# A change to a kernel

A Trainium2 kernel in raw Bass. Each change is traced through the code before it is run; then its result is given, and at the end why.

## The inputs

From the reference program:

~~~python
D_MODEL = 1024
BATCH = 1
SEQ = 1024
DEPTH = 1
GLA_HEADS = 4
GLA_DK = D_MODEL // 16
GLA_DV = D_MODEL // 8
GLA_RANK = 16
GLA_GATE_NORM = 16.0
ML_HEADS = 4
ML_DK = D_MODEL // 16
ML_DV = D_MODEL // 8
ML_CONV = 4
S5_GROUP = 16
S5_WIDTH = D_MODEL // 2
S5_GROUPS = S5_WIDTH // S5_GROUP
S5_STATE = 64
S5_DT_MIN = 0.001
S5_DT_MAX = 0.1
CHUNK = 64
FFN_HIDDEN = ((8 * D_MODEL + 767) // 768) * 256
N_BRANCH = 3
RMS_EPS = 1e-6
IN_SIZES = (
    GLA_HEADS * GLA_DK,
    GLA_HEADS * GLA_DK,
    GLA_HEADS * GLA_DV,
    GLA_RANK,
    GLA_HEADS * GLA_DV,
    ML_HEADS * ML_DK,
    ML_HEADS * ML_DK,
    ML_HEADS * ML_DV,
    ML_HEADS,
    ML_HEADS,
    ML_HEADS * ML_DV,
    S5_WIDTH,
    N_BRANCH * D_MODEL,
)
IN_DIM = sum(IN_SIZES)
DEPTH_2 = 2
MEM_LEN = 256
HEAD_DIM = 64
N_MIX_HEADS = D_MODEL // HEAD_DIM
N_MEM_HEADS = 4
N_TOK_HEADS = N_MIX_HEADS - N_MEM_HEADS
TOK_WIDTH = N_TOK_HEADS * HEAD_DIM
MEM_WIDTH = N_MEM_HEADS * HEAD_DIM
Q_LORA = 384
def setup_inputs(seed=0):
    out = dict(first_inputs(seed))
    for name, value in second_inputs(seed + 1).items():
        if name != "x":
            out[name + "_2"] = value
    return out
def setup_inputs(seed=0):
    import zlib
    import numpy as np
    out = dict(_drawn_inputs(seed))
    spreads = {}
    factors = {'ml_conv_b': 6.677,
     'ml_i_b': 7.322,
     's5_lam_re': 200.0,
     's5_glu_b': 8.0,
     'branch_gate_b': 8.0,
     'mla_q_norm_2': 8.0,
     'mla_kv_norm_2': 8.0,
     'lru_conv_b_2': 20.096,
     'lru_b_rgate_2': 64.0,
     'lru_b_igate_2': 56.961,
     'ln_g_2': 40.268,
     'ln_b_2': 21.52}
    for name, (base, spread) in spreads.items():
        noise = np.random.default_rng([zlib.crc32(name.encode()), seed]).standard_normal(out[name].shape)
        drawn = base * np.exp(spread * noise) if base else spread * noise
        out[name] = jnp.asarray(drawn.astype(out[name].dtype))
    for name, factor in factors.items():
        out[name] = (out[name] * factor).astype(out[name].dtype)
    return out
~~~

## The kernel

This version passes the check below. Parts that the changes do not touch are left out, as marked.

~~~python
import math
from contextlib import ExitStack
import numpy as np
import concourse.bass as bass
from concourse import mybir
F32 = mybir.dt.float32
F32R = mybir.dt.float32r
I32 = mybir.dt.int32
ACT = mybir.ActivationFunctionType
ALU = mybir.AluOpType
AX = mybir.AxisListType
P = 128
D = 1024
T = 1024
DT = D // P
HALF = 512
CH = T // P
RING = 4
# ... lines 19 to 22 left out
SLOT = 8
STEPS = 8
HEADS = 4
DK = 64
FFN = 2816
FT = FFN // P
# ... lines 29 to 32 left out
EPS = 1e-6
# ... lines 34 to 39 left out
    at = 0
# ... lines 41 to 51 left out
def _constants():
    at = 0
# ... lines 54 to 56 left out
        at += n
# ... lines 58 to 65 stand in the diff
    def loop(self, i, per):
        self.i, self.per, self.k = i, per, 0
    def __call__(self, ins):
        self.k += 1
        ins.then_inc(self.count.sem, 1)
# ... lines 71 to 73 left out
        self.eng.wait_ge(self.count.sem, value)
    def close(self, iters=1):
        if self.i is not None:
            assert self.k == self.per, (self.k, self.per)
        self.count.n += self.k * iters
class Part:
    def __init__(self, sp=None, pe=None, act=None, dve=None, pool=None):
        self.sp, self.pe, self.act, self.dve, self.pool = sp, pe, act, dve, pool
# ... lines 82 to 85 left out
        first = min(waiting, key=lambda w: w[:2])
        yield first[0]
        at = next(first[2], None)
# ... lines 89 to 94 left out
    for _ in ordered(*programs):
        pass
MM = 0.231
def build(nc, a):
    ctx = ExitStack()
    with ctx:
        names = {}
        spans = []
        def sb_in(scope, name, shape, dt=F32, high=False):
# ... lines 104 to 115 left out
        def sb(name, shape, dt=F32):
# ... lines 117 to 124 stand in the diff
        w_hi = sb("w_hi", [P, RING, SLOT, P], F32R)
        w_lo = sb("w_lo", [P, RING, SLOT, P], F32R)
        vec = sb("vec", [P, NVEC])
        cst = sb("cst", [P, NCONST])
        mod = sb("mod", [P, 48])
        fold = sb("fold", [P, 32])
        act0 = sb("act0", [P, 8])
        def V(name, j=0, n=1):
            at = VEC[name][0]
            return vec[:, at + j:at + j + n]
        def C(name, lo=0, hi=None):
            at, n = CONST[name]
            return cst[:, at + lo:at + (n if hi is None else hi)]
        ident, ones = C("ident"), C("ones")
# ... lines 139 to 142 left out
        act_free = sem("act_free")
# ... lines 144 to 148 left out
        loaded = sem("loaded")
        stored = sem("stored")
# ... lines 151 to 154 left out
        free = {"act": act_free, "dve": dve_free}
# ... lines 156 to 180 left out
        def three(w, x, out, start, stop, cols=None):
# ... lines 182 to 187 left out
        def linear(nm, kt, rhs, plan, emit, own=None, ntok=T, split_to=None, aside=None,
                   aside_act=None):
            ktp = kt
            U = len(plan)
# ... lines 192 to 290 left out
                def _(act):
                    if aside_act is not None:
                        aside_act(act)
                    evacuate("act", act)
                @block.vector
                def _(dve):
                    if aside is not None:
                        aside(dve)
                    evacuate("dve", dve)
# ... lines 300 to 324 left out
        def token_major(chunks, cols, kt, lhs, dest, aside=None, aside_act=None):
# ... lines 326 to 331 left out
                def _(sp):
                    feed_raw(sp, None, s0, slots)
# ... lines 334 to 367 left out
                def _(pool):
                    for sl in range(slots):
                        rest_of_slot(pool, None, s0 + sl + RING, slots)
            pe_done.n += slots - 1 + chunks
            stream["slot"] += slots
        squared, sum_ready, pool_sum = sem("squared"), sem("sum_ready"), sem("pool_sum")
# ... lines 374 to 380 stand in the diff
            tail = [n - 2, n - 1] if joint and n >= 6 else []
            head = [t for t in range(n) if t not in tail]
            pool_squares = tail if not center else []
            with ExitStack() as scope:
                sq = sb_in(scope, "norm_sq", [P, n if joint else 2, T])
# ... lines 386 to 403 left out
                def diagonal(g, column):
# ... lines 405 to 410 stand in the diff
                            pe.wait_ge(sum_ready.sem, b_sum + 1)
                            narrow(sq[:, 0], 0, 7)
                            pe.wait_ge(diag_ready.sem, b_diag + 1)
                            spread(0, 2)
                        if joint:
                            pe.wait_ge(sum_ready.sem, b_sum + first + 1)
# ... lines 417 to 540 left out
                def _(sp):
                    together([p.sp(sp) for p in parts if p.sp])
                @block.tensor
                def _(pe):
                    together([p.pe(pe) for p in parts if p.pe])
                @block.scalar
                def _(act):
                    link = Link(act, act_own)
                    together([p.act(act, link) for p in parts if p.act])
                    link.close()
                @block.vector
                def _(dve):
                    link = Link(dve, dve_own)
                    together([p.dve(dve, link) for p in parts if p.dve])
                    link.close()
                @block.gpsimd
                def _(pool):
                    link = Link(pool, pool_own)
                    together([p.pool(pool, link) for p in parts if p.pool])
                    link.close()
        class Outbox:
            def __init__(self, scope, name, n):
                self.tile, self.n, self.used = sb_in(scope, name, [P, n, T]), n, 0
                self.sems = [sem(f"{name}_{j}") for j in range(n)]
# ... lines 565 to 572 left out
                    def _(sp):
                        for count in self.sems:
                            sp.wait_ge(count.sem, count.n)
# ... lines 576 to 586 left out
        PAIRS = ((4, 5), (6, 7))
        def claim(banks, e, value):
            before = {}
            for b in banks:
                if b in bank_free:
# ... lines 592 to 640 stand in the diff
                todo = [(event, 0, job) for job, event in job_at.items() if plan[job[0]] == e]
                if e == "act":
                    todo += [(event, 1, sl) for sl, event in slot_at.items()]
                def program(eng, link):
                    for event, kind, job in sorted(todo):
                        yield time_of[event] + 0.1 + 0.1 * kind
                        eng.wait_ge(pe_done.sem, base + event)
                        if kind:
# ... lines 649 to 661 stand in the diff
                return program
            def on_pool(pool, link):
                for sl in range(slots):
                    yield time_of[slot_at[sl]] + 1.4
                    rest_of_slot(pool, None, s0 + sl + RING, slots)
# ... lines 667 to 681 stand in the diff
            step = 3 * MM * pace
            jobs = []
# ... lines 684 to 728 left out
            def on_pool(pool, link):
                for sl in range(RING):
                    yield slot_time(sl) + 1.4
                    rest_of_slot(pool, None, s0 + sl + RING, RING)
            fetch = prefetch(s0, RING, [slot_time(sl) for sl in range(RING)])
            def stores(sp):
                for c in range(0, CH, 2):
                    yield time_of(c + 1) + 1.5
                    for j in jobs[c:c + 2]:
                        sp.wait_ge(free[j[2]].sem, j[3])
                    sp.dma_start(store[1](c // 2), jobs[c][4][0]).then_inc(jobs[c][4][1], 16)
            def on_sp(sp):
                return ordered(fetch(sp), stores(sp)) if store else fetch(sp)
            part = Part(on_sp, on_pe, takes("act"), takes("dve"), on_pool)
# ... lines 743 to 748 stand in the diff
                @block.scalar
                def _(act):
                    for t in range(n):
# ... lines 752 to 756 left out
                        nc.scalar.activation(parts[0][:, t], src(t), ACT.Copy).then_inc(act_out.sem, 1)
                def rest(eng, vec_eng, t):
                    eng.wait_ge(act_out.sem, b_act + t + 1)
# ... lines 760 to 768 left out
                def _(pool):
                    for t in range(1, n, 2):
                        rest(pool, nc.gpsimd, t)
# ... lines 772 to 779 left out
                def _(sp):
                    sp.dma_start(dst, src).then_inc(loaded.sem, 16)
                    loaded.n += 16
                    sp.wait_ge(loaded.sem, loaded.n)
# ... lines 784 to 790 left out
        def finish(count):
            with nc.Block() as block:
                @block.sync
                def _(sp):
                    sp.wait_ge(count.sem, count.n)
        x0_scope = ctx.enter_context(ExitStack())
        x0 = sb_in(x0_scope, "x0", [P, DT, T], high=True)
        h_scope = ctx.enter_context(ExitStack())
# ... lines 799 to 836 left out
            def _(pool):
                for n in range(RING):
                    rest_of_slot(pool, None, n, 0)
# ... lines 840 to 875 left out
        H = split_in(h_scope, "h", DT)
# ... lines 877 to 879 left out
        def moving(parts):
            return lambda u, k, h: tuple(x[:, k, h * HALF:(h + 1) * HALF] for x in parts)
        def by_chunk(parts):
            return lambda k, c: tuple(x[:, k, c * P:(c + 1) * P] for x in parts)
        from_h = moving(H)
        def copy_to(dest):
            def emit(e, link, m, u, src, i):
                if e == "act":
                    return nc.scalar.activation(dest(m), src, ACT.Copy)
                return nc.vector.tensor_copy(dest(m), src)
            return emit
        def act_to(dest, func, bias=None, scale=1.0):
            def emit(e, link, m, u, src, i):
                return nc.scalar.activation(dest(m), src, func, bias=bias(m) if bias else 0.0, scale=scale)
# ... lines 894 to 913 left out
                def _(dve):
                    nc.vector.memset(raw[:, :, 0:3], 0.0)
# ... lines 916 to 923 left out
            def emit(e, link, m, cols, tile, src):
                return nc.scalar.activation(tile, src, ACT.Sigmoid, bias=V("gate_b", 8 * b + m))
# ... lines 926 to 928 left out
        def merge_part(at, n, b, parts, scope, outbox, banks, pace=1.0, split_to=None):
# ... lines 930 to 985 left out
        with ExitStack() as s2:
# ... lines 987 to 992 left out
            begin([(loaded, a2[:], a["gla_a2"]), (loaded, masks[:], a["masks"])])
# ... lines 994 to 1000 stand in the diff
                return v[:, :, 1 << lev:], v[:, :, :1 << lev]
            def packed(ap, lev):
                return ap.rearrange("p (b j) -> p b j", j=1 << lev)
            def emit(e, link, m, cols, tile, src):
# ... lines 1005 to 1013 left out
            def scores():
# ... lines 1015 to 1088 left out
                def on_dve(dve, link):
# ... lines 1090 to 1124 left out
                    for lev in range(8):
# ... lines 1126 to 1145 left out
                        if lev < 7:
                            for c4 in quads:
# ... lines 1148 to 1156 left out
                                ins.then_inc(qe_s.sem, 1)
                return Part(None, on_pe, on_act, on_dve, on_pool)
            def rows(sp):
                yield heads_in.end + 3.0
                sp.wait_ge(free["act"].sem, small_in)
                for j in range(2):
                    sp.dma_start(rows_out[j], small[32 + 32 * j:36 + 32 * j]).then_inc(rows_written.sem, 16)
# ... lines 1164 to 1169 stand in the diff
        with ExitStack() as s2:
# ... lines 1171 to 1173 left out
            st = sb_in(s2, "gla_stat", [P, 2, HEADS * CH])
# ... lines 1175 to 1186 left out
            def emit(e, c, src):
                return nc.scalar.activation(v[:, c], src, ACT.Copy) if e == "act" else nc.vector.tensor_copy(v[:, c], src)
# ... lines 1189 to 1191 left out
            def outputs():
# ... lines 1193 to 1278 left out
                def on_dve(dve, link):
# ... lines 1280 to 1309 left out
                    def diagonal(h):
                        if h >= 2:
                            dve.wait_ge(spread_t.sem, h - 1)
                        nc.vector.tensor_tensor(dg[:, h % 2], ident.unsqueeze(1).broadcast_to([P, CH, P]),
                                                st[:, 1, h * CH:(h + 1) * CH].unsqueeze(2).broadcast_to([P, CH, P]),
                                                ALU.mult).then_inc(diag_s.sem, 1)
                    for h in range(HEADS + 1):
# ... lines 1317 to 1319 left out
                        if h:
                            dve.wait_ge(spread_t.sem, h)
                            nc.vector.scalar_tensor_tensor(Y[:, h - 1], Y[:, h - 1], V("gla_norm_w", h - 1),
                                                           pair[(h - 1) % 2], ALU.mult, ALU.mult
# ... lines 1324 to 1329 stand in the diff
        ml_qk_out = nc.dram_tensor("ml_qk_out", (P, 4, T), F32, kind="Internal").ap()
        s5_u_out = nc.dram_tensor("s5_u_out", (P, 4, T), F32, kind="Internal").ap()
        with ExitStack() as s2:
# ... lines 1333 to 1336 left out
            gated_s, hi_s, part_s = sem("gla_gated"), sem("gla_hi"), sem("gla_lo")
            conv_s, silu_s = sem("ml_conv"), sem("ml_silu")
            def emit(e, link, m, cols, tile, src):
                if m >= 2:
                    link.eng.wait_ge(gated_s.sem, m - 1)
                return nc.scalar.activation(gr[:, m % 2, cols], src, ACT.Silu)
# ... lines 1343 to 1360 left out
            def emit(e, link, m, cols, tile, src):
                if m >= 2:
                    link.eng.wait_ge(conv_s.sem, m - 1)
                return nc.scalar.activation(raw[:, m % 2, 3:3 + T], src, ACT.Copy)
# ... lines 1365 to 1398 left out
            def emit(e, link, m, cols, tile, src):
                return nc.scalar.activation(by_step(tile), by_block(src), ACT.Copy)
# ... lines 1401 to 1418 left out
        def merge(b, g, merged, parts, split=None):
# ... lines 1420 to 1426 left out
        spilled = nc.dram_tensor("spilled_sum", (P, DT, T), F32, kind="Internal").ap()
# ... lines 1428 to 1706 left out
            def emit(e, tile, src):
                return nc.scalar.activation(tile, src, ACT.Copy) if e == "act" else nc.vector.tensor_copy(tile, src)
            values = dense_tokens(0.0, by_chunk(H), emit, (6, 7), 1.45, (outbox, lambda j: ml_v_out[:, 2 * j:2 * j + 2].rearrange("p c d -> p (c d)")))
            gating_ = gate_to_memory(values.end, 2, outbox, (6, 7), 1.45)
            def emit(e, link, m, cols, tile, src):
                return nc.scalar.activation(tile, src, ACT.Sigmoid)
# ... lines 1713 to 1720 left out
            def _(act):
                for t in range(4):
                    nc.scalar.activation(by_block(Y[:, t]), by_step(u_[:, t]), ACT.Gelu_apprx_tanh)
# ... lines 1724 to 1736 left out
        with ExitStack() as scope:
# ... lines 1738 to 1757 left out
            with ExitStack() as s2:
# ... lines 1759 to 1790 left out
                with nc.Block() as block:
# ... lines 1792 to 1895 left out
                    def _(pe):
# ... lines 1897 to 1973 left out
                        for h in heads:
                            if h >= 2:
                                pe.wait_ge(y_s.sem, h - 1)
                            spread(pair[h % 2], rx, h, inv_t)
        mp_scope = ctx.enter_context(ExitStack())
        MP = split_in(mp_scope, "merged_parts", DT)
        with ExitStack() as scope:
            YP = split_in(scope, "y_parts", 4)
            with ExitStack() as s2:
                og = sb_in(s2, "ml_gate", [P, 4, T])
                begin([(loaded, og[:], ml_og_out)])
                finish(loaded)
# ... lines 1986 to 2019 stand in the diff
            hs = tuple(sb_in(scope, f"hid_{part}", [P, RING, HALF], F32R) for part in ("hi", "lo"))
            s0, base, b_dve, b_act = stream["slot"], pe_done.n, dve_out.n, act_out.n
            b_free = {e: free[e].n for e in free}
            ends = {"act": (0, 2, 4, 6), "dve": (1, 3, 5, 7)}
# ... lines 2024 to 2026 left out
                def _(sp):
                    feed_raw(sp, None, s0, 2 * FT)
# ... lines 2029 to 2054 left out
                def _(pool):
                    for j in range(2 * FT):
                        rest_of_slot(pool, None, s0 + j + RING, 0)
# ... lines 2058 to 2091 left out
        def attention(iters, U, dq, keys_n, scale, q_of, k_of, v_of, out_of, sfx, rounded, project=None):
# ... lines 2093 to 2123 left out
            J = len(jobs)
# ... lines 2125 to 2142 left out
            with ExitStack() as scope:
# ... lines 2144 to 2153 left out
                with nc.Block() as block:
                    if causal:
                        @block.sync
                        def _(sp):
                            looped(sp, lambda i: feed_raw(sp, i, s0, U))
                        @block.gpsimd
                        def _(pool):
                            looped(pool, lambda i: [rest_of_slot(pool, i, s0 + u + RING, U) for u in range(U)])
                    @block.tensor
                    def _(pe):
                        def body(i):
# ... lines 2165 to 2192 left out
                            def maxima(u, b):
# ... lines 2194 to 2197 left out
                                if causal:
                                    n_keys = (b + 1) * P
                                    for lo in range(0, n_keys, HALF):
                                        hi = min(lo + HALF, n_keys)
# ... lines 2202 to 2209 stand in the diff
                                            o[:, j * MEM:(j + 1) * MEM],
# ... lines 2211 to 2364 left out
                    def _(dve):
                        nc.vector.memset(km[64:65], 1.0)
                        nc.vector.memset(vm[:], 1.0)
# ... lines 2368 to 2384 left out
                    def _(dve):
                        for u in (1, 3):
                            nc.vector.tensor_copy(qr[:, u], qm[0:64, u])
# ... lines 2388 to 2393 left out
        def close_layer(layer, Z, z_scope, g, x, split=None):
            with ExitStack() as s2:
                ZP = split_in(s2, "z_parts", DT)
                split_block(DT, lambda t: Z[:, t], ZP, mul=lambda t: g[:, t])
                def emit(e, link, m, u, src, i):
                    return nc.vector.scalar_tensor_tensor(x[:, m], x[:, m], ALPHA, src, ALU.mult, ALU.add)
                finish(loaded)
# ... lines 2401 to 2407 stand in the diff
        up = slice(64, 128)
        rope_scope = ctx.enter_context(ExitStack())
# ... lines 2410 to 2415 left out
        with ExitStack() as scope:
# ... lines 2417 to 2478 left out
            vh = sb_in(scope, "vh", [P, 2, CH, P])
# ... lines 2480 to 2488 stand in the diff
                n = s0 + u
# ... lines 2490 to 2519 left out
        X3 = sb_in(x3_scope, "x3", [P, DT, T])
        h_scope = ctx.enter_context(ExitStack())
# ... lines 2522 to 2525 left out
        H = split_in(h_scope, "h", DT, high=True)
        from_h = moving(H)
# ... lines 2528 to 2532 left out
        with ExitStack() as scope:
# ... lines 2534 to 2580 left out
            with nc.Block() as block:
# ... lines 2582 to 2605 left out
                def _(act):
# ... lines 2607 to 2614 left out
                    for t in range(6):
                        act.wait_ge(dve_out.sem, b_dve + 8 + t)
                        nc.scalar.activation(th[:, t], th[:, t], ACT.Sqrt, scale=-1.0).then_inc(act_out.sem, 1)
# ... lines 2618 to 2620 left out
        x3_scope = ctx.enter_context(ExitStack())
# ... lines 2622 to 2633 stand in the diff
    out = np.zeros((ktp or kt, P, P), np.float32)
    out[:kt, :, at:at + m] = w.reshape(kt, P, m)
# ... lines 2636 to 2656 left out
    at, parts = 0, []
# ... lines 2658 to 2704 left out
        at, n = VEC[name]
# ... lines 2706 to 2726 left out
        at, n = CONST[name]
# ... lines 2728 to 2780 left out
~~~

## The check

Each version is built for the chip and then run in the instruction-level simulator with its race detector on. The run must end, and the outputs must be finite and agree with the reference within bounds. A version can fail by a data race, a semaphore race, a deadlock, NaN or inf, wrong values, a read of memory that it has not written, or a refusal by the build. The simulator fills memory that was never written with NaN and refuses most reads of bytes that still belong to an earlier tile. The race detector takes semaphore waits and drains, with what follows from them, as order. Queue order serves between TensorE's matmuls and transposes, except in the row-tile case below; on another engine it does not order a compute instruction's write after an earlier compute instruction's read, whatever the distance. It also counts as data races, when nothing orders them, two engines on one PSUM bank and 32-partition quadrant, reads included; two matmuls from different row tiles of one tiling mode into one bank and quadrant; and two Pool instructions in which different Q7 cores both read or both write the same 16 partitions, the cores being counted from each operand's start partition. A wait on an engine's compute instruction covers its earlier compute instructions. Most reads of SBUF or PSUM bytes last written under another tensor's name are refused, padding included.

## Change 1, to the kernel above

~~~diff
--- before.py
+++ after.py
@@ -58,8 +58,10 @@
     return at
 NCONST = _constants()
 class Count:
-    def __init__(self, sem):
-        self.sem, self.n = sem, 0
+    def __init__(self, sem, n=0):
+        self.sem, self.n = sem, n
+    def at(self, k):
+        return self.sem, self.n + k
 class Link:
     def __init__(self, eng, count):
         self.eng, self.count, self.k, self.i, self.per = eng, count, 0, None, 0
@@ -117,8 +119,14 @@
             return sb_in(ctx, name, shape, dt)
         def split_in(scope, name, n, cols=T, high=False):
             return tuple(sb_in(scope, f"{name}_{part}", [P, n, cols], F32R, high) for part in ("hi", "lo"))
+        spare = []
         def sem(name):
             return Count(ctx.enter_context(nc.semaphore(name)))
+        def sem_again(name):
+            return spare.pop(0) if spare else sem(name)
+        def over(counts):
+            for count, times in counts:
+                spare.append(Count(count.sem, count.n + times))
         ps = ctx.enter_context(nc.psum_tensor("ps", [P, 8, HALF], F32))
         pair = [ps[:, 2 * p:2 * p + 2, :].rearrange("p a n -> p (a n)") for p in range(4)]
         raw_w = sb("raw_w", [P, RAW, SLOT * P])
@@ -374,7 +382,7 @@
         centered, stat_ready, root_ready = sem("centered"), sem("stat_ready"), sem("root_ready")
         diag_ready, scaled, hi_ready = sem("diag_ready"), sem("scaled"), sem("hi_ready")
         def norm(src, n, groups, width, scale, out=None, bias=None, residual=None, gate=None, center=False,
-                 split=None, kept=0):
+                 split=None, kept=0, store=None):
             out = out or src
             joint = groups == 1
             assert joint or groups == n
@@ -405,6 +413,14 @@
                     return nc.vector.tensor_tensor(dg[:, g], ident.unsqueeze(1).broadcast_to([P, CH, P]),
                                                    column.unsqueeze(2).broadcast_to([P, CH, P]), ALU.mult)
                 with nc.Block() as block:
+                    @block.sync
+                    def _(sp):
+                        if store is not None:
+                            for t in range(n):
+                                sp.wait_ge(hi_ready.sem, b_hi + t + 1)
+                                sp.dma_start(store[:, t], out(t)).then_inc(stored.sem, 16)
+                            stored.n += 16 * n
+                            sp.wait_ge(stored.sem, stored.n)
                     @block.tensor
                     def _(pe):
                         if center:
@@ -592,49 +608,71 @@
                     before[bank_free[b][0]] = max(bank_free[b][1], before.get(bank_free[b][0], 0))
                 bank_free[b] = (e, value)
             return [(free[f].sem, v) for f, v in before.items()]
-        def dense(at, nm, kt, rhs, plan, emit, banks, pace=1.0, store=None):
+        def dense(at, nm, kt, rhs, plan, emit, banks, pace=1.0, store=None, jobs=None, needs=None, due=None):
             s0, base = stream["slot"], pe_done.n
             slots = -(-nm * kt // SLOT)
-            whole = isinstance(banks[0], tuple)
-            parts = [(0, 1)] if whole else [(0,), (1,)]
-            step = 3 * len(parts[0]) * MM * pace
-            order = [(u, hs, k) for u in range(nm) for hs in parts for k in range(kt)]
-            last_use = {}
+            if jobs is None:
+                jobs = [(u, hs) for u in range(nm) for hs in ([(0, 1)] if isinstance(banks[0], tuple) else [(0,), (1,)])]
+            singles = [b for p in banks for b in p] if isinstance(banks[0], tuple) else list(banks)
+            order = [(u, hs, k) for u, hs in jobs for k in range(kt)]
+            starts, now = [], at
+            for u, hs, k in order:
+                if due:
+                    now = max(now, due[hs[-1]])
+                starts.append(now)
+                now += 3 * len(hs) * MM * pace
+            ends = starts[1:] + [now]
+            slot_of = lambda u, k: (u * kt + k) // SLOT
+            first_use, last_use = {}, {}
             for i, (u, hs, k) in enumerate(order):
-                last_use[(u * kt + k) // SLOT] = i
+                first_use.setdefault(slot_of(u, k), i)
+                last_use[slot_of(u, k)] = i
             job_at, slot_at, time_of, marks = {}, {}, {}, set()
             for i, (u, hs, k) in enumerate(order):
-                sl = (u * kt + k) // SLOT
+                sl = slot_of(u, k)
                 if k == kt - 1 or last_use[sl] == i:
                     marks.add(i)
-                    time_of[len(marks)] = at + (i + 1) * step
+                    time_of[len(marks)] = ends[i]
                     if k == kt - 1:
                         job_at[(u, hs)] = len(marks)
                     if last_use[sl] == i:
                         slot_at[sl] = len(marks)
-            jobs, freed, boxes = {}, [], []
-            for u in range(nm):
+            places, freed, boxes, place = {}, {}, {}, 0
+            for u, hs in jobs:
                 e = plan[u]
-                boxes.append(store[0].place() if store else None)
-                for hs in parts:
-                    taken = banks[len(jobs) % len(banks)]
-                    free[e].n += 1
-                    jobs[(u, hs)] = (taken if whole else (taken,), claim(taken if whole else (taken,), e, free[e].n))
-                freed.append(free[e].n)
+                if u not in boxes:
+                    boxes[u] = store[0].place() if store else None
+                if len(hs) == 2:
+                    place += place % 2
+                taken = tuple(singles[(place + j) % len(singles)] for j in range(len(hs)))
+                place += len(hs)
+                free[e].n += 1
+                places[(u, hs)] = (taken, claim(taken, e, free[e].n))
+                for h in hs:
+                    freed[(u, h)] = free[e].n
+            done = [max(freed[(u, h)] for h in range(2)) for u in range(nm)]
+            last_job = {u: (u, hs) for u, hs in jobs}
+            first_job = {u: (u, hs) for u, hs in reversed(jobs)}
             pe_done.n += len(marks)
             stream["slot"] += slots
             def on_pe(pe):
+                there = set()
                 for i, (u, hs, k) in enumerate(order):
-                    yield at + i * step
-                    t = u * kt + k
-                    n = s0 + t // SLOT
-                    taken, before = jobs[(u, hs)]
+                    yield starts[i]
+                    taken, before = places[(u, hs)]
                     for wait in before if k == 0 else ():
                         pe.wait_ge(*wait)
-                    if t % SLOT == 0 and hs == parts[0]:
+                    n = s0 + slot_of(u, k)
+                    if first_use[slot_of(u, k)] == i:
                         pe.wait_ge(w_split.sem, n + 1)
-                    mm = three((w_hi[:, n % RING, t % SLOT], w_lo[:, n % RING, t % SLOT]),
-                               [rhs(u, k, h) for h in hs], [ps[:, b] for b in taken], k == 0, k == kt - 1)
+                    for h in hs:
+                        if needs and (k, h) not in there:
+                            there.add((k, h))
+                            for wait in needs(k, h):
+                                pe.wait_ge(*wait)
+                    t = (u * kt + k) % SLOT
+                    mm = three((w_hi[:, n % RING, t], w_lo[:, n % RING, t]), [rhs(u, k, h) for h in hs],
+                               [ps[:, b] for b in taken], k == 0, k == kt - 1)
                     if i in marks:
                         mm.then_inc(pe_done.sem, 1)
             def takes(e):
@@ -649,13 +687,13 @@
                             round_slot(eng, None, s0 + job + RING, slots)
                             continue
                         u, hs = job
-                        taken = jobs[job][0]
+                        taken = places[job][0]
                         cols = slice(hs[0] * HALF, (hs[-1] + 1) * HALF)
-                        src = pair[taken[0] // 2] if whole else ps[:, taken[0]]
+                        src = pair[taken[0] // 2] if len(hs) == 2 else ps[:, taken[0]]
                         tile = None
                         if store:
                             tile, box, before, _ = boxes[u]
-                            if before and hs == parts[0]:
+                            if before and job == first_job[u]:
                                 eng.wait_ge(box, before)
                             tile = tile[:, cols]
                         emit(e, link, u, cols, tile, src).then_inc(free[e].sem, 1)
@@ -667,15 +705,16 @@
             fetch = prefetch(s0, slots, [time_of[slot_at[sl]] for sl in range(slots)])
             def stores(sp):
                 for u in range(nm):
-                    yield time_of[job_at[(u, parts[-1])]] + 1.5
-                    sp.wait_ge(free[plan[u]].sem, freed[u])
+                    yield time_of[job_at[last_job[u]]] + 1.5
+                    sp.wait_ge(free[plan[u]].sem, done[u])
                     sp.dma_start(store[1](u), boxes[u][0]).then_inc(boxes[u][1], 16)
             def on_sp(sp):
                 return ordered(fetch(sp), stores(sp)) if store else fetch(sp)
             part = Part(on_sp, on_pe, takes("act"), takes("dve") if "dve" in plan else None, on_pool)
-            part.end = at + len(order) * step
-            part.freed = freed
-            part.written = [(box[1], box[3]) for box in boxes] if store else None
+            part.end = now
+            part.job_end = {job: time_of[event] for job, event in job_at.items()}
+            part.freed, part.freed_half = done, freed
+            part.written = [(boxes[u][1], boxes[u][3]) for u in range(nm)] if store else None
             return part
         def dense_tokens(at, lhs, dest, banks, pace=1.0, store=None):
             s0, base = stream["slot"], pe_done.n
@@ -743,6 +782,55 @@
             part.end = time_of(CH - 1)
             part.written = [(j[4][1], j[4][3]) for j in jobs[::2]] if store else None
             return part
+        half_narrow, half_stat, half_root, half_diag, half_spread = (sem("half_narrow"), sem("half_stat"), sem("half_root"),
+                                                             sem("half_diagonal"), sem("half_spread"))
+        def statistic(at, total, ready, bank, width, dg, st, root=True):
+            nt = half_narrow.n = half_narrow.n + 1
+            ds = half_diag.n = half_diag.n + 1
+            tt = half_spread.n = half_spread.n + 1
+            if root:
+                ss = half_stat.n = half_stat.n + 1
+                rs = half_root.n = half_root.n + 1
+            chunks = HALF // P
+            def on_pe(pe):
+                yield at
+                for wait in ready:
+                    pe.wait_ge(*wait)
+                for c in range(chunks):
+                    mm = nc.tensor.matmul(ps[:, bank, c:c + 1], total[:, c * P:(c + 1) * P], ones[:, 0:1], start=True,
+                                          stop=True)
+                mm.then_inc(half_narrow.sem, 1)
+                yield at + (5.4 if root else 2.8)
+                pe.wait_ge(half_diag.sem, ds)
+                nc.tensor.matmul(ps[:, bank], ones, dg.rearrange("p c j -> p (c j)"), start=True, stop=True
+                                 ).then_inc(half_spread.sem, 1)
+            def diagonal():
+                nc.vector.tensor_tensor(dg, ident.unsqueeze(1).broadcast_to([P, chunks, P]),
+                                        st[:, 1].unsqueeze(2).broadcast_to([P, chunks, P]), ALU.mult
+                                        ).then_inc(half_diag.sem, 1)
+            def on_dve(dve, link):
+                yield at + 1.5
+                dve.wait_ge(half_narrow.sem, nt)
+                if not root:
+                    link(nc.vector.tensor_scalar(st[:, 1], ps[:, bank, 0:chunks], 1.0 / width, None, ALU.mult))
+                    diagonal()
+                    return
+                nc.vector.tensor_scalar(st[:, 0], ps[:, bank, 0:chunks], 1.0 / width, EPS, ALU.mult, ALU.add
+                                        ).then_inc(half_stat.sem, 1)
+                yield at + 3.6
+                dve.wait_ge(half_root.sem, rs)
+                link(nc.vector.reciprocal(st[:, 1], st[:, 1]))
+                diagonal()
+            def on_act(act, link):
+                yield at + 1.8
+                act.wait_ge(half_stat.sem, ss)
+                nc.scalar.activation(st[:, 1], st[:, 0], ACT.Sqrt).then_inc(half_root.sem, 1)
+            part = Part(None, on_pe, on_act if root else None, on_dve)
+            part.done = (half_spread.sem, tt)
+            return part
+        tokens = lambda h: slice(h * HALF, (h + 1) * HALF)
+        LATE_HALVES = [(u, (0, 1)) for u in range(4)] + [(u, (h,)) for h in range(2) for u in range(4, 8)]
+        EARLY_HALVES = [(u, (h,)) for h in range(2) for u in range(4)]
         def split_block(n, src, parts, mul=None, func=None):
             b_act, b_dve, b_own = act_out.n, dve_out.n, act_own.n
             with nc.Block() as block:
@@ -994,7 +1082,7 @@
             diag_t, diag_s = sem("gla_diag"), sem("gla_diag_taken")
             z_t, z_s, soft_s, cum_s = sem("gla_z"), sem("gla_z_taken"), sem("gla_soft"), sem("gla_cum")
             args_s, decay_s, qe_s, ke_s = sem("gla_args"), sem("gla_decay"), sem("gla_qe"), sem("gla_ke")
-            level_t, level_s, zero_s = sem("gla_level"), sem("gla_level_taken"), sem("gla_zeroed")
+            level_t, level_s = sem("gla_level"), sem("gla_level_taken")
             quads, halves = range(2), range(2)
             def split_level(ap, lev):
                 v = ap.rearrange("p (b j) -> p b j", j=2 << lev)
@@ -1164,6 +1252,8 @@
                 rows_written.n += 32
             side_by_side(heads_in, gate_to_memory(heads_in.end, 0, outbox, PAIRS, 1.4), scores(), Part(rows))
             finish(rows_written)
+            over([(diag_t, 4), (diag_s, 8), (z_t, 2), (z_s, 2), (soft_s, 2), (cum_s, 2), (args_s, 7), (decay_s, 7),
+                  (qe_s, 14), (ke_s, 14), (level_t, 14), (level_s, 28)])
         small_scope.close()
         y_scope = ctx.enter_context(ExitStack())
         Y = sb_in(y_scope, "y", [P, 4, T], high=True)
@@ -1324,6 +1414,9 @@
                                                            ).then_inc(normed_s.sem, 1)
                 return Part(None, on_pe, on_act, on_dve)
             side_by_side(values, gate_to_memory(values.end, 1, outbox, PAIRS, 1.3), outputs())
+            over([(rest_s, 1), (grown_s, 1), (last_s, 1), (fall_s, 1), (turned_s, 1), (keys_t, 4), (keys_s, 4),
+                  (state_t, 1), (state_s, 1), (y_t, 4), (y_s, 4), (sq_s, 4), (sum_t, 4), (mean_s, 1), (root_s, 1),
+                  (diag_s, 4), (spread_t, 4), (normed_s, 4)])
         gla_scope.close()
         yp_scope = ctx.enter_context(ExitStack())
         YP = split_in(yp_scope, "y_parts", 4)
@@ -1986,34 +2079,166 @@
                 split_block(4, lambda t: Y[:, t], YP, mul=lambda t: og[:, t])
             side_by_side(merge_part(0.0, 2, 1, YP, scope, None, PAIRS, 1.0, MP))
         y_scope.close()
-        x_scope = ctx.enter_context(ExitStack())
-        x1 = sb_in(x_scope, "x1", [P, DT, T])
-        with ExitStack() as scope:
-            x0 = sb_in(scope, "x0_again", [P, DT, T])
-            begin([(loaded, x0[:], a["x"])])
-            linear(8, 8, moving(MP), ["act", "dve", "act", "dve"], copy_to(lambda m: x1[:, m]))
-            mp_scope.close()
-            finish(loaded)
-            norm(lambda t: x1[:, t], DT, 1, D, lambda t: fold[:, 8 + t:9 + t], residual=lambda t: x0[:, t])
-        begin([(stored, spilled, x1[:])])
-        h_scope = ctx.enter_context(ExitStack())
-        H = split_in(h_scope, "h", DT, high=True)
+        H = MP
         from_h = moving(H)
-        norm(lambda t: x1[:, t], DT, 1, D, lambda t: fold[:, 16 + t:17 + t], bias=lambda t: mod[:, 24 + t:25 + t],
-             split=H, kept=stored.n)
-        x_scope.close()
         hid_scope = ctx.enter_context(ExitStack())
         hid = sb_in(hid_scope, "ffn_hidden", [P, FT, T])
-        b_free = act_free.n
+        x1, x0 = hid[:, 2:10], hid[:, 10:18]
+        sq, total = hid[:, 18:20], hid[:, 20]
+        with ExitStack() as scope:
+            dg = hid[:, 21].rearrange("p (h c j) -> p h c j", h=2, j=P)
+            st = sb_in(scope, "half_stat", [P, 4, 2, HALF // P])
+            tmp = sb_in(scope, "half_scaled", [P, 4, HALF])
+            x0_s, sq_s, acc_s = sem_again("x0_loaded"), sem_again("mix_squares"), sem_again("mix_sums")
+            app_s, res_s, sq2_s, acc2_s = sem_again("mix_scaled"), sem_again("mix_added"), sem_again("mix_squares2"), sem_again("mix_sums2")
+            scaled_s, biased_s, hi_s, lo_dve_s, lo_pool_s = (sem_again("ffn_scaled"), sem_again("ffn_biased"), sem_again("ffn_hi"),
+                                                             sem_again("ffn_lo_dve"), sem_again("ffn_lo_pool"))
+            place = {job: n for n, job in enumerate(LATE_HALVES)}
+            def emit(e, link, m, cols, tile, src):
+                hs = (0, 1) if m < 4 else (cols.start // HALF,)
+                n = place[(m, hs)]
+                if n >= 3:
+                    link.eng.wait_ge(*acc_s.at(n - 2))
+                nc.scalar.activation(sq[:, n % 2, cols] if n else total, src, ACT.Square).then_inc(sq_s.sem, 1)
+                return nc.scalar.activation(x1[:, m, cols], src, ACT.Copy)
+            mixed = dense(0.0, 8, 8, moving(MP), ["act"] * 8, emit, PAIRS, jobs=LATE_HALVES)
+            def sums(dve, link):
+                for n, (m, hs) in enumerate(LATE_HALVES[1:], 1):
+                    yield mixed.job_end[(m, hs)] + 0.8
+                    cols = slice(hs[0] * HALF, (hs[-1] + 1) * HALF)
+                    dve.wait_ge(*sq_s.at(n + 1))
+                    if n > 1:
+                        dve.wait_ge(*acc_s.at(n - 1))
+                    nc.vector.tensor_tensor(total[:, cols], total[:, cols], sq[:, n % 2, cols], ALU.add
+                                            ).then_inc(acc_s.sem, 1)
+            ends = [mixed.job_end[(7, (h,))] for h in range(2)]
+            parts = [mixed, Part(dve=sums)]
+            H_AT = [ends[0] + 30.5, ends[1] + 33.5]
+            def residual(h, ready):
+                A = ends[h] + 9.0
+                cols = tokens(h)
+                def on_sp(sp):
+                    for t in range(8):
+                        yield A + 1.7 * t + 3.0
+                        sp.wait_ge(*res_s.at(8 * h + t + 1))
+                        sp.dma_start(spilled[:, t, cols], x1[:, t, cols]).then_inc(stored.sem, 16)
+                def on_dve(dve, link):
+                    for t in range(10):
+                        yield A + 1.7 * t
+                        if t < 8:
+                            if t == 0:
+                                dve.wait_ge(*ready)
+                            nc.vector.scalar_tensor_tensor(x1[:, t, cols], x1[:, t, cols], fold[:, 8 + t:9 + t],
+                                                           ps[:, 2 * h], ALU.mult, ALU.mult).then_inc(app_s.sem, 1)
+                            if t % 2 == 0:
+                                dve.wait_ge(*app_s.at(8 * h + t + 1))
+                                if t == 0:
+                                    dve.wait_ge(*x0_s.at(16))
+                                if t:
+                                    dve.wait_ge(*res_s.at(8 * h + t))
+                                nc.vector.tensor_tensor(x1[:, t, cols], x1[:, t, cols], x0[:, t, cols], ALU.add
+                                                        ).then_inc(res_s.sem, 1)
+                        if t >= 3:
+                            dve.wait_ge(*sq2_s.at(8 * h + t - 1))
+                            if t > 3:
+                                dve.wait_ge(*acc2_s.at(7 * h + t - 3))
+                            nc.vector.tensor_tensor(total[:, cols], total[:, cols], sq[:, t % 2, cols], ALU.add
+                                                    ).then_inc(acc2_s.sem, 1)
+                def on_pool(pool, link):
+                    for t in range(1, 8, 2):
+                        yield A + 1.7 * t + 0.8
+                        pool.wait_ge(*app_s.at(8 * h + t + 1))
+                        pool.wait_ge(*res_s.at(8 * h + t))
+                        pool.wait_ge(*x0_s.at(16))
+                        nc.gpsimd.tensor_tensor(x1[:, t, cols], x1[:, t, cols], x0[:, t, cols], ALU.add
+                                                ).then_inc(res_s.sem, 1)
+                def on_act(act, link):
+                    for t in range(8):
+                        yield A + 1.7 * t + 1.8
+                        act.wait_ge(*res_s.at(8 * h + t + 1))
+                        if t >= 3:
+                            act.wait_ge(*acc2_s.at(7 * h + t - 2))
+                        nc.scalar.activation(sq[:, t % 2, cols] if t else total[:, cols], x1[:, t, cols], ACT.Square
+                                             ).then_inc(sq2_s.sem, 1)
+                return Part(on_sp, None, on_act, on_dve, on_pool)
+            def normed(h, ready):
+                A = H_AT[h]
+                cols = tokens(h)
+                def on_dve(dve, link):
+                    for t in range(10):
+                        yield A + 1.1 * t
+                        if t < 8:
+                            n = 8 * h + t
+                            if t == 0:
+                                dve.wait_ge(*ready)
+                            if n >= 4:
+                                if t % 2:
+                                    dve.wait_ge(*lo_pool_s.at((n - 4) // 2 + 1))
+                                else:
+                                    dve.wait_ge(*lo_dve_s.at((n - 4) // 2 + 1))
+                            nc.vector.scalar_tensor_tensor(tmp[:, n % 4], x1[:, t, cols], fold[:, 16 + t:17 + t],
+                                                           ps[:, 2 * h + 1], ALU.mult, ALU.mult).then_inc(scaled_s.sem, 1)
+                        if t >= 2 and t % 2 == 0:
+                            n = 8 * h + t - 2
+                            dve.wait_ge(*hi_s.at(n + 1))
+                            nc.vector.scalar_tensor_tensor(H[1][:, t - 2, cols], tmp[:, n % 4], mod[:, 22 + t:23 + t],
+                                                           H[0][:, t - 2, cols].bitcast(F32), ALU.add, ALU.subtract
+                                                           ).then_inc(lo_dve_s.sem, 1)
+                def on_act(act, link):
+                    for t in range(8):
+                        yield A + 1.1 * t + 0.8
+                        n = 8 * h + t
+                        act.wait_ge(*scaled_s.at(n + 1))
+                        if t % 2 == 0:
+                            nc.scalar.activation(H[0][:, t, cols], tmp[:, n % 4], ACT.Identity,
+                                                 bias=mod[:, 24 + t:25 + t]).then_inc(hi_s.sem, 1)
+                        else:
+                            nc.scalar.activation(tmp[:, n % 4], tmp[:, n % 4], ACT.Identity,
+                                                 bias=mod[:, 24 + t:25 + t]).then_inc(biased_s.sem, 1)
+                            act.wait_ge(*biased_s.at(n // 2 + 1))
+                            nc.scalar.activation(H[0][:, t, cols], tmp[:, n % 4], ACT.Copy).then_inc(hi_s.sem, 1)
+                def on_pool(pool, link):
+                    for t in range(1, 8, 2):
+                        yield A + 1.1 * t + 2.0
+                        n = 8 * h + t
+                        pool.wait_ge(*hi_s.at(n + 1))
+                        nc.gpsimd.tensor_tensor(H[1][:, t, cols], tmp[:, n % 4], H[0][:, t, cols].bitcast(F32),
+                                                ALU.subtract).then_inc(lo_pool_s.sem, 1)
+                return Part(None, None, on_act, on_dve, on_pool)
+            acc_at = [sum(1 for m, hs in LATE_HALVES[1:] if place[(m, hs)] <= place[(7, (h,))]) for h in range(2)]
+            for h in range(2):
+                first = statistic(ends[h] + 2.0, total[:, tokens(h)], [acc_s.at(acc_at[h])], 2 * h, D, dg[:, h], st[:, 2 * h])
+                second = statistic(ends[h] + (24.0 if h == 0 else 26.0), total[:, tokens(h)], [acc2_s.at(7 * h + 7)],
+                                   2 * h + 1, D, dg[:, h], st[:, 2 * h + 1])
+                parts += [first, residual(h, first.done), second, normed(h, second.done)]
+            def emit(e, link, m, cols, tile, src):
+                if e == "act":
+                    return nc.scalar.activation(hid[:, m // 2, cols], src, ACT.Silu)
+                link.eng.wait_ge(free["act"].sem, hidden.freed_half[(m - 1, cols.start // HALF)])
+                return nc.vector.tensor_tensor(hid[:, m // 2, cols], hid[:, m // 2, cols], src, ALU.mult)
+            def there(k, h):
+                return [(lo_pool_s if k % 2 else lo_dve_s).at((8 * h + k) // 2 + 1)]
+            hidden = dense(H_AT[0] + 5.5, 4, 8, from_h, ["act", "dve"] * 2, emit, PAIRS, jobs=EARLY_HALVES, needs=there,
+                           due=[A + 5.5 for A in H_AT])
+            def begin_x0(sp):
+                yield -1.0
+                sp.dma_start(x0, a["x"]).then_inc(x0_s.sem, 16)
+                yield hidden.end
+                stored.n += 16 * 16
+                sp.wait_ge(stored.sem, stored.n)
+            side_by_side(*parts, hidden, Part(begin_x0))
+            over([(x0_s, 16), (sq_s, 12), (acc_s, 11), (app_s, 16), (res_s, 16), (sq2_s, 16), (acc2_s, 14),
+                  (scaled_s, 16), (biased_s, 8), (hi_s, 16), (lo_dve_s, 8), (lo_pool_s, 8)])
+        b_free, late = act_free.n, hid[:, 2:FT]
         def emit(e, link, m, u, src, i):
             tile = i * 2 + u // 2
             if e == "act":
-                link(nc.scalar.activation(hid[:, tile], src, ACT.Silu))
+                link(nc.scalar.activation(late[:, tile], src, ACT.Silu))
                 return nc.scalar.activation(act0[:, 4:5], act0[:, 4:5], ACT.Copy)
             link.eng.wait_ge(act_free.sem, i * 2 + (b_free + u // 2 + 1))
-            return nc.vector.tensor_tensor(hid[:, tile], hid[:, tile], src, ALU.mult)
-        linear(2 * FT, 8, from_h, ["act", "dve", "act", "dve"], emit, own={"act": 2})
-        h_scope.close()
+            return nc.vector.tensor_tensor(late[:, tile], late[:, tile], src, ALU.mult)
+        linear(2 * FT - 4, 8, from_h, ["act", "dve", "act", "dve"], emit, own={"act": 2})
+        mp_scope.close()
         x2_scope = ctx.enter_context(ExitStack())
         X2 = sb_in(x2_scope, "x2", [P, DT, T], high=True)
         with ExitStack() as scope:
@@ -2202,8 +2427,8 @@
                                         nc.tensor.matmul(o[:, lo:hi], rounded(u)[0][:, b * P:(b + 1) * P],
                                                          rounded(u)[1][:, lo:hi], start=True,
                                                          stop=(hi != n_keys))
-                                    mm = nc.tensor.matmul(o[:, b * P:n_keys], ident, C("mask_qk"), start=False,
-                                                          stop=True)
+                                    mm = nc.tensor.matmul(o[:, b * P:n_keys], masks_r[:, 0], masks_r[:, 1],
+                                                          start=False, stop=True)
                                 else:
                                     for j in range(4):
                                         mm = nc.tensor.matmul(
@@ -2401,7 +2626,8 @@
                 linear(8, 8, moving(ZP), ["dve"] * (4 if layer == 0 else 8), emit)
             z_scope.close()
             norm(lambda t: x[:, t], DT, 1, D, lambda t: V("ln_g", 8 * layer + t),
-                 bias=lambda t: V("ln_b", 8 * layer + t), center=True, split=split)
+                 bias=lambda t: V("ln_b", 8 * layer + t), center=True, split=split,
+                 store=a["out"] if layer == 1 else None)
         h_scope = ctx.enter_context(ExitStack())
         H = split_in(h_scope, "h", DT)
         from_h = moving(H)
@@ -2480,9 +2706,12 @@
             vt = sb_in(scope, "vt", [P, T])
             qr = sb_in(scope, "q_rounded", [QK, T], F32R)
             kr = sb_in(scope, "k_rounded", [QK, T], F32R)
+            masks_r = sb_in(scope, "masks_rounded", [P, 2, P], F32R)
             with nc.Block() as block:
                 @block.vector
                 def _(dve):
+                    for j, name in enumerate(("ident", "mask_qk")):
+                        nc.vector.tensor_copy(masks_r[:, j], C(name))
                     nc.vector.memset(vh[:], 1.0)
                     nc.vector.tensor_copy(kr[64:96], kh[64:96, 0])
             def project(pe, i, u, pair_of, s0):
@@ -2622,12 +2851,6 @@
         X3 = sb_in(x3_scope, "x3", [P, DT, T], high=True)
         begin([(loaded, X3[:], spilled)])
         close_layer(1, Z, z_scope, g, X3)
-        with nc.Block() as block:
-            @block.sync
-            def _(sp):
-                sp.dma_start(a["out"], X3[:]).then_inc(stored.sem, 16)
-                stored.n += 16
-                sp.wait_ge(stored.sem, stored.n)
 def _tiles(w, ktp=None, at=0):
     k, m = w.shape
     kt = k // P
~~~

### Trace

1. Hunks in order.
- `Count` gains a start value and `at(k)`.
- `sem_again`/`over` recycle finished semaphores with their old totals.
- `norm` gains `store` on sync.
- `dense` gains `jobs`, `needs`, `due`; bank and slot bookkeeping is rewritten.
- `statistic` adds half-token sums in banks 2h and 2h+1, with `half_*` semaphores.
- `zero_s` goes; two `over` lists are added.
- Output mix, residual, second norm and four FFN columns become one side-by-side block. `hid` tiles 2–21 are scratch, `H = MP`, and `linear` shrinks to 40 columns.
- The causal mask matmul uses F32R `masks_r`.
- The final store moves into `norm`.

2. Recycled semaphores. `spare.pop(0)` hands out twelve, exactly the first list: `x0_s`=diag_t(4), `sq_s`=diag_s(8), `acc_s`=z_t(2), `app_s`=z_s(2), `res_s`=soft_s(2), `sq2_s`=cum_s(2), `acc2_s`=args_s(7), `scaled_s`=decay_s(7), `biased_s`=qe_s(14), `hi_s`=ke_s(14), `lo_dve_s`=level_t(14), `lo_pool_s`=level_s(28). The visible qe loop, `if lev < 7` over two quads, gives 14. The other totals lie in left-out lines. `x0_s` starts at 4 and its DMA takes it to 20; the wait is `at(16)`=20. The Trainium skill's DMA page advises a dedicated semaphore, 0 at first DMA use. The arithmetic here is exact and no second DMA shares it, but that advice is departed from; a residual risk.

3. `dense` without `jobs`. Banks (6,7): `singles[place % 2]` alternates as before. PAIRS: place 0,2,4 gives (4,5),(6,7),(4,5), as before. With LATE_HALVES, four full jobs leave place at 8, so the eight half jobs take 4,5,6,7,4,5,6,7, each claimed through `claim`. Source is `pair[...]` for two halves, else one bank. Slots: u=4..7 are used in both halves, four slots against RING 4; `last_use` lies in half 1, so none is reloaded early, and `first_use` places the `w_split` wait. Sound.

4. Squares in the mix. Job 0 writes `total`; job n writes `sq[n%2]`. Job 3 waits `acc_s.at(1)`, the add that read sq[1]; job 11 waits at(9). Add n waits `sq_s.at(n+1)` and `acc_s.at(n-1)`. Eleven adds; `acc_at` = 7 and 11. Closed.

Does DVE read `x1` before ACT's Copy? The Square increments `sq_s` before the Copy, so `sq_s` does not cover it. But `residual` waits `half_spread`, whose diagonal follows `dve.wait_ge(half_root.sem, rs)`; that Sqrt is later on ACT than the Copy, and a wait covers earlier ones.

5. Order of statistics. Ticket numbers go first(0), second(0), first(1), second(1). Half 1 takes 4·8·0.693 = 22.18, so first(1) begins at ends0+24.18 and second(0) at ends0+24.0. PE narrows 24.0/24.18, spreads 29.4/29.58; DVE 25.5/25.68 and 27.6/27.78; ACT 25.8/25.98. Queue order matches ticket order, by 0.18. `dg[:, h]` rewritten by second(h): DVE has waited a later narrow on PE, which covers the earlier spread. Banks 0–3 are apart from 4–7.

6. Residual, two engines on `res_s`. DVE even t>0 waits `res_s.at(8h+t)`, Pool odd t the same, so increments are chained. At h=1, t=0 there is no such wait: can increment 9 precede 8? DVE's t=9 of h=0 (A+15.3 = ends0+24.3) waited `sq2_s.at(8)`, whose Square waited `res_s.at(8)`; h=1 begins at ends0+31.18. Ordered.

`sq` reuse: ACT t waits `acc2_s.at(7h+t-2)`, the add of square t−2. Adds run t=3..9, seven per half, with sq[t%2] holding square t−2. PE's second narrow waits 7h+7. `total` rewritten at t=0 follows PE's first narrow through `ready`. Closed.

7. Normed half. tmp slot n%4: even n waits `lo_dve_s`, odd n waits `lo_pool_s`, at (n-4)//2+1. n=5 waits pool 1, the subtract of n=1; n=8 waits dve 3, that of n=4; n=15 waits pool 6, that of n=11. Even bias `mod[:, 22+t]` at t=2 is mod 24. Odd tiles wait `biased_s.at(n//2+1)` before the Copy. Values agree.

8. Can writing H spoil MP reads? mixed half 0 finishes with (7,(0,)); its evacuation feeds acc 7, which feeds first(0), then second(0), then `scaled_s` and `hi_s`. Half 1 columns are untouched until normed(1), behind acc 11. No race.

9. Deadlock by cross-engine time. Every wait's producer has a smaller time: sq2 index t−2 at 1.7t−1.6 before DVE 1.7t; acc2 at 1.7t before ACT 1.7t+1.8; Pool t−1 at 1.7t−0.9 before DVE; lo_pool at 1.1t−2.4; hi at 1.1t−1.4. second(0)'s narrow waits an add at 24.3, and that add needs nothing later from PE. No cycle.

10. `hidden`. needs: k=0,h=0 dve 1; k=7 pool 4; k=0,h=1 dve 5. Each lo waited its hi. m//2 gives tiles 0 and 1, outside scratch. DVE waits `freed_half[(m-1,h)]`. `late` holds 20 tiles for 40/4=10 trips of 2; weight slots 4+40=44 match 2·FT. `late` is written only after the block, where `begin_x0` waits all sixteen `stored` DMAs.

11. Operands. Pool reads only SBUF. The scalar_tensor_tensor ops take at most one PSUM input each. `masks_r` is written by DVE in a Block before attention; both F32R operands are [P,128].

12. `norm` store. It waits `hi_ready.sem` at b_hi+t+1 with `split` None. Whether `hi_ready` rises once per output tile there is in left-out lines. Its final `stored` wait replaces the removed block's.

13. Space. MP 64 + hid 88 + tmp 8 KiB + w 32 = 192 KiB, plus raw_w (RAW unseen) and constants; MP now sits open where H was. The total cannot be formed, nor the allocator seen.

14. Forecast: no fault follows from the printed lines. The riskiest new access is DVE's read of `x1` after ACT's Copy, closed by `dve.wait_ge(half_root.sem, rs)`. Remaining doubts are the recycled totals, `hi_ready` without a split, and space. A pass is expected.

Verdict before the run: it passes the check (chance of passing: 70 in 100).

### Result

The version passed the check. It also gave the right result on a Trainium2 chip.

## Why change 1 passed

A near version deadlocked:

~~~text
DeadlockException: Deadlock detected!
simulate(): machine quiescent with 46 timeline(s) still parked — deadlock:
  core 0 I-7899: parked on SemWait { wait: SyncWait { sync_type: semaphore, id: 103, ant_name: Some("w_split"), wait_mode: sem_ge_imm, wait_value: Some(80), wait_reg: None }, receive_overhead_ns: 0 }
  core 0 I-8483: parked on SemWait { wait: SyncWait { sync_type: semaphore, id: 157, ant_name: Some("gla_level_taken"), wait_mode: sem_ge_imm, wait_value: Some(36), wait_reg: None }, receive_overhead_ns: 29 }
~~~

From that version to this one:

~~~diff
--- before.py
+++ after.py
@@ -609,5 +609,5 @@
                 bank_free[b] = (e, value)
             return [(free[f].sem, v) for f, v in before.items()]
-        def dense(at, nm, kt, rhs, plan, emit, banks, pace=1.0, store=None, jobs=None, needs=None):
+        def dense(at, nm, kt, rhs, plan, emit, banks, pace=1.0, store=None, jobs=None, needs=None, due=None):
             s0, base = stream["slot"], pe_done.n
             slots = -(-nm * kt // SLOT)
@@ -618,4 +618,6 @@
             starts, now = [], at
             for u, hs, k in order:
+                if due:
+                    now = max(now, due[hs[-1]])
                 starts.append(now)
                 now += 3 * len(hs) * MM * pace
@@ -2217,5 +2219,6 @@
             def there(k, h):
                 return [(lo_pool_s if k % 2 else lo_dve_s).at((8 * h + k) // 2 + 1)]
-            hidden = dense(H_AT[0] + 5.5, 4, 8, from_h, ["act", "dve"] * 2, emit, PAIRS, jobs=EARLY_HALVES, needs=there)
+            hidden = dense(H_AT[0] + 5.5, 4, 8, from_h, ["act", "dve"] * 2, emit, PAIRS, jobs=EARLY_HALVES, needs=there,
+                           due=[A + 5.5 for A in H_AT])
             def begin_x0(sp):
                 yield -1.0
~~~

The easiest place to break is the order in which `ordered` places instructions on each in-order queue. The rule comes from the code: a wait must not be queued ahead of work that its own producer needs.

With `MM = 0.231`, a half job lasts 5.54. Half 0 of `hidden` starts at `ends[0]` + 36.0 and stops at + 58.18. `H_AT[1]` is `ends[0]` + 55.68.

Without `due`, half 1 starts at + 58.18 and its first job is timed to end at + 63.72. ACT's `pe_done` wait for that job is queued at + 63.82, ahead of the t = 7 work in `normed` at + 64.18. That job's k = 7 matmul needs `lo_pool_s`, which follows that ACT work. This is a cycle. Slot 0's `rest_of_slot`, at + 65.12, also precedes Pool's last subtract at + 65.38.

The message fits. `gla_level_taken` >= 36 is the recycled `lo_pool_s`, 28 + 8, so PE is parked at k = 7. The `w_split` >= 80 wait is therefore not PE's, and the line that makes it is left out.

`now = max(now, due[hs[-1]])` moves the start to + 61.18. ACT's wait then falls at + 66.82 and Pool's at + 68.12, behind the work they need.

The trace in hindsight. The forecast was right, but the deciding place was not examined: step 9's "No cycle" never set `hidden`'s ACT and Pool entries against `normed`, and step 14 named the `x1` read as riskiest instead.

Step 9, "Every wait's producer has a smaller time", is false: second(0)'s narrow is at `ends[0]` + 24.0 and its add at + 24.3, as that step itself goes on to note; it is harmless.

Steps 2, 12 and 13 rested partly on left-out lines. The pass settles their doubts about recycled totals, `hi_ready` and space, and the printed 36 agrees with 28 + 8.

To carry over. When a change merges several programs onto in-order queues by estimated times, check that each engine's wait on a consumer is queued after that engine's own work which the consumer needs. Recount those times for every half or stage.
